# A change to a kernel

A Trainium2 kernel in raw Bass. Each change is traced through the code before it is run; then its result is given, and at the end why.

## The inputs

From the reference program:

~~~python
D_MODEL = 1024
BATCH = 1
SEQ = 256
DEPTH = 1
N_MEM = 256
EPS = 1e-6
NEG = -1e30
A_HEADS = 16
A_HEAD_DIM = 64
A_WIDTH = A_HEADS * A_HEAD_DIM
MOBA_BLOCK = 256
MOBA_TOPK = 3
MOBA_Q_CHUNK = 32
ROPE_THETA = 10000.0
B_HEADS = 8
B_KEY_DIM = 128
B_VAL_DIM = D_MODEL // B_HEADS
B_KEY_WIDTH = B_HEADS * B_KEY_DIM
B_VAL_WIDTH = B_HEADS * B_VAL_DIM
HGRN_CHUNK = 64
X_HEADS = 4
X_HEAD_DIM = D_MODEL // X_HEADS
FFN_HIDDEN = ((8 * D_MODEL + 3 * 256 - 1) // (3 * 256)) * 256
IN_WIDTHS = (A_WIDTH, A_WIDTH, A_WIDTH, B_KEY_WIDTH, B_KEY_WIDTH, B_VAL_WIDTH, B_VAL_WIDTH, D_MODEL, D_MODEL)
IN_WIDTH = A_WIDTH * 3 + B_KEY_WIDTH * 2 + B_VAL_WIDTH * 2 + D_MODEL * 2
DEPTH_2 = 2
CTX_LEN = 256
GRID_W = 64
N_MIXERS = 2
N_LAYERS_A = (DEPTH_2 + 1) // 2
N_LAYERS_B = DEPTH_2 // 2
BRANCH_WIDTH = D_MODEL
DA_HEAD_DIM = 64
DA_HEADS = BRANCH_WIDTH // (2 * DA_HEAD_DIM)
DA_QK_WIDTH = DA_HEADS * 2 * DA_HEAD_DIM
DA_IN_WIDTH = 2 * DA_QK_WIDTH + 2 * BRANCH_WIDTH
def setup_inputs(seed=0):
    out = dict(first_inputs(seed))
    for name, value in second_inputs(seed + 1).items():
        if name != "x":
            out[name + "_2"] = value
    return out
def setup_inputs(seed=0):
    import zlib
    import numpy as np
    out = dict(_drawn_inputs(seed))
    spreads = {}
    factors = {'norm_mix_g': 5.298,
     'hgrn_lb_logits': 2.695,
     'hgrn_norm_g': 7.691,
     'norm_x_g': 8.0,
     'norm_mem_g': 8.0,
     'norm_ffn_g': 3.948,
     'final_norm_g': 2.808,
     'ada_b_2': 2.678,
     'post_g_2': 2.721,
     'a_subln_g_2': 3.35,
     'b_qk_g_2': 8.0}
    for name, (base, spread) in spreads.items():
        noise = np.random.default_rng([zlib.crc32(name.encode()), seed]).standard_normal(out[name].shape)
        drawn = base * np.exp(spread * noise) if base else spread * noise
        out[name] = __import__('jax').numpy.asarray(drawn.astype(out[name].dtype))
    for name, factor in factors.items():
        out[name] = (out[name] * factor).astype(out[name].dtype)
    return out
~~~

## The kernel

This version passes the check below. Parts that the changes do not touch are left out, as marked.

~~~python
import math
from contextlib import ExitStack
import numpy as np
import concourse.bass as bass
from concourse import mybir
F32 = mybir.dt.float32
F32R = mybir.dt.float32r
I32 = mybir.dt.int32
U32 = mybir.dt.uint32
ALU = mybir.AluOpType
ACT = mybir.ActivationFunctionType
AX_X = mybir.AxisListType.X
P = 128
T = 256
D = 1024
DT = D // P
# ... lines 17 to 19 left out
FT = FFN // P
# ... lines 21 to 28 left out
LEVELS = 7
TWO_PI = 2 * math.pi
PI_A = 6.28125
PI_B = float(np.float32(int((TWO_PI - PI_A) * 2 ** 20) / 2 ** 20))
PI_C = TWO_PI - PI_A - PI_B
ROUND = 1.5 * 2 ** 23
PI_F = 3.1415925
# ... lines 36 to 43 left out
RAW, HL, LOOK = 7, 4, 3
NLIN = 3
def program(nc, dram, out_dram):
    ctx = ExitStack()
    with ctx:
        base = 16512
        SLAB = DT * T * 4
        at = [base]
# ... lines 52 to 66 left out
        rot = place("rot", [P, 2, 512])
# ... lines 68 to 70 left out
        rt = ms
        mhalf = place("mhalf", [P, 1])
        ident = place("ident", [P, P])
        ones = place("ones", [P, P])
        causal = place("causal", [P, 2 * P])
        hmask_at = at[0]
        hmask = place("hmask", [P, LEVELS, P], U32)
        tab2 = place("tab2", [P, 4, T], F32, hmask_at)
        cs1 = place("cs1", [P, 2, T])
        cols = place("cols", [P, NCOLS])
        ada = place("ada", [P, 48, 2])
        stat = place("stat", [P, 4, 4, 2])
# ... lines 83 to 86 left out
        xT = slab("xT", 0, [DT, T])
        XH, XL = slab("XH", 1, [DT, T], F32R), slab("XL", 2, [DT, T], F32R)
        Q, K = slab("Q", 3, [DT, T]), slab("K", 4, [DT, T])
# ... lines 90 to 106 left out
        FH, FL = slab("FH", 7, [FT, T], F32R), slab("FL", 10, [FT, T], F32R)
# ... lines 108 to 125 left out
        lin = [psum(f"lin{i}") for i in range(NLIN)]
# ... lines 127 to 139 left out
        pool_const = sem("pool_const")
        const_in, x_in, mem_in, x_again, ctx_in, tab_in = (sem(n) for n in
                                                            ("const_in", "x_in", "mem_in", "x_again", "ctx_in", "tab_in"))
        tables = sem("tables")
        tables_act = sem("tables_act")
# ... lines 145 to 147 left out
        ms_ready, rt_ready = sem("ms_ready"), sem("rt_ready")
        bc_ready, rstd_ready = sem("bc_ready"), sem("rstd_ready")
# ... lines 150 to 164 left out
        dve_chain, act_chain = sem("dve_chain"), sem("act_chain")
        stored = sem("stored")
        def col(name, i=0):
            return cols[:, COLS[name][0] + i:COLS[name][0] + i + 1]
# ... lines 169 to 171 left out
        steps = []
        tiles = []
        n_lin = [0]
# ... lines 175 to 184 left out
        def lin_step(stage, t, kts, feat, op, width, evac, kind="split", part=None):
# ... lines 186 to 208 left out
            pos = n_split[0]
# ... lines 210 to 247 left out
        def sq_step(N, k, src, K=DT, after=None, kind="sq"):
            s = new_sq(N, k, src, N["w"] // P, K)
            s["after"] = after
            s["pos"] = n_split[0]
            if kind == "sq":
                steps.append(("sq", s))
                return
            if k:
                steps.append(("sqmm", N["late"]))
            N["late"] = s
            steps.append(("sqa", s))
# ... lines 259 to 270 left out
        def gain_step(k, src, gain, H, L, after=None, pos=None):
# ... lines 272 to 275 left out
        def shift_step(N, layer, st, src, H, L, pos=None):
# ... lines 277 to 296 left out
        def rope_step(dst, halves, cos, sin, after_g=None, after_res=None):
            steps.append(("rope", {"r": n_rope[0], "dst": dst, "half": halves, "cos": cos, "sin": sin,
                                   "after_g": after_g, "after_res": after_res, "slot": len(rot_uses)}))
            n_rope[0] += 1
            rot_uses.append(("rope", n_rope[0]))
        ada_at = [0]
        def ada_some(k):
            for _ in range(k):
# ... lines 305 to 314 left out
                steps.append(("adamm", {"g": g, "k": kt, "pair": pair, "stream": pair[1]["i"] + 1}))
# ... lines 316 to 319 left out
        def attention(new_units, fill, fill_first=False):
# ... lines 321 to 337 left out
            for u in todo[0]["units"]:
                steps.append(("score_mm", u))
                steps.append(("score_exp", u))
            prev = None
            for j, cb in enumerate(todo):
                steps.append(("pscale", cb))
                nxt = todo[j + 1]["units"] if j + 1 < len(todo) else []
                for u in nxt:
                    steps.append(("score_mm", u))
                for u in nxt:
                    steps.append(("score_exp", u))
# ... lines 349 to 354 left out
                steps.append(("transp", cb))
# ... lines 356 to 359 left out
            steps.append(("values_out", prev))
        pvs = []
        NX = new_norm(D, T)
# ... lines 363 to 399 stand in the diff
            qh, kk_ = Q[r:r + 64, j, :], K[r:r + 64, j, :]
            u = {"segs": [(0, 128, causal[:, 128:256]), (128, 256, causal[:, :])], "scale": A_HD ** -0.5, "rt": None,
                 "mm": [(0, 128, qh[:, 0:128], kk_[:, 0:128], True, True),
# ... lines 403 to 405 left out
            return {"units": [u], "blocks": [(0, 0), (128, 128), (256, 256)], "out": (r, 64),
# ... lines 407 to 409 left out
                    "evac": ("split", [(AH[:, j, :], AL[:, j, :], slice(0, T))])}
        todo = [(n, t, ("R", d, NX), True) for n, d in (("q_b", qb), ("f_b", fb)) for t in range(8)]
        todo += [("i_b", t, ("tok", ib, t, NX), False) for t in range(0, 8, 2)]
        todo += [(n, t, ("R", d, NX), True) for n, d in (("og_b", og), ("g_a", ga), ("g_b", gb)) for t in range(8)]
        n_gates, filled, mixes = [0], [], []
        def gate_piece(a, fn):
            n_gates[0] += 1
            steps.append(("gates", {"g": n_lin[0] - 1, "a": a, "fn": fn}))
            return n_gates[0]
        def gate_pieces():
            while mixes:
                steps.append(("fmix", mixes.pop(0)))
            while filled:
                n, a, t = filled.pop(0)
# ... lines 424 to 426 left out
        def fill_w():
            gate_pieces()
            for _ in range(3):
                if todo:
                    n, t, ev, feat = todo.pop(0)
# ... lines 432 to 503 left out
        def residual(stage, op, kts, gain, H, L, beside=None, ada_each=0):
# ... lines 505 to 586 left out
        N5, _ = residual("ffn_out", operand(FH, FL), FT, None, None, None, ctx_norm, ada_each=1)
# ... lines 588 to 663 left out
        def fill_da():
            h, part = divmod(fills[0], 3)
# ... lines 666 to 753 left out
        late, roped_3 = None, []
# ... lines 755 to 762 left out
        for t in range(8):
            lin_step("q_3", t, DT, True, W3x, T, ("qk3", QB, ("qk_g", 0), q_norms[t]))
            finish(late)
            late = {"sq": lin_sq[0], "g": n_lin[0] - 1, "t": t}
# ... lines 767 to 769 left out
        for t in range(GQ_KV):
# ... lines 771 to 774 left out
            late = {"sq": lin_sq[0], "N": k_norms[t], "t": None}
# ... lines 776 to 782 left out
        for part in range(2):
# ... lines 784 to 809 left out
        def fill_gq():
            t, part = divmod(fills_3[0], 2)
# ... lines 812 to 859 left out
        def lin_done(eng, s):
            if s["part"] == 0:
                eng.wait_ge(half_done, s["half"])
            else:
                eng.wait_ge(w_used, s["pos"])
        def source_ready(eng, after, first):
            if after is None:
                eng.wait_ge(x_in, 16)
            elif after == "mem":
                eng.wait_ge(mem_in, 16)
            elif after == "ctx":
                eng.wait_ge(ctx_in, 16)
            elif after[0] == "hg":
                eng.wait_ge(hg_out, after[1])
            elif after[0] == "g":
                after_lin(eng, after[1])
            elif after[0] == "res":
                eng.wait_ge(res_ready, after[1])
            elif after[0] == "heads":
# ... lines 879 to 890 left out
        def rot_free(eng, slot):
            if slot >= 2:
# ... lines 893 to 895 left out
                elif kind == "z":
                    eng.wait_ge(gate_used, n)
                else:
                    eng.wait_ge(lin_out[n % NLIN], n // NLIN + 1)
        block = ctx.enter_context(nc.Block())
        @block.sync
# ... lines 902 to 910 stand in the diff
                    old = tiles[i - RAW]
                    if old["kind"] == "split":
                        sp.wait_ge(w_hi_ready, old["s"] + 1)
                        sp.wait_ge(w_lo_ready, old["s"] + 1)
                    else:
                        sp.wait_ge(ada_used, old["a"] + 1)
                n = tile["n"] * P
                sp.dma_start(raw[:, i % RAW, 0:n], dram[tile["stage"]][tile["t"], :, tile["k"] * P:tile["k"] * P + n])\
# ... lines 919 to 921 left out
            for k in range(0, DT, 2):
                sp.wait_ge(res_ready, last_res - DT + k + 2)
                sp.dma_start(out_dram[:, k:k + 2, :], X2[:, k:k + 2, :]).then_inc(stored, 16)
            sp.wait_ge(stored, 16 * DT // 2)
# ... lines 926 to 934 stand in the diff
            def linear(s):
                if "members" in s:
                    if s is s["members"][0]:
# ... lines 938 to 940 left out
                if "bc" in s:
                    bc(s["bc"])
            def begin(s):
                begun.append(s["g"])
                products(s, range(DT // 2))
            def products(s, ks):
                g = s["g"]
                bank = lin[g % NLIN]
# ... lines 949 to 1010 left out
            def side_by_side(members):
# ... lines 1012 to 1025 left out
                for k in range(DT):
# ... lines 1027 to 1030 left out
                    for s in members:
                        slot = s["pieces"][0]["s"] % HL
                        bank = lin[s["g"] % NLIN]
# ... lines 1034 to 1053 left out
            def adaturn(s):
# ... lines 1055 to 1057 left out
                for i in range(4):
                    last = nc.tensor.transpose(o_bank[:, i * P:(i + 1) * P], adaT[:, i * P:(i + 1) * P], ident[:, :])
                last.then_inc(ada_turned, 1)
            def sq(s):
                own, bank = s["N"]["own"], s["N"]["bank"]
                pe.wait_ge(sq2_ready if own else sq_ready, s["m"] + 1)
                c0 = s["N"].get("col", 0)
                if s["k"] == 0 and not c0:
                    if own:
                        pe.wait_ge(pt_ready, s["combos"])
                        pe.wait_ge(heads_out, s["groups"])
                        pe.wait_ge(exped, unit_gq)
                    pe.wait_ge(const_in, 80)
                    if s["n_rt"]:
# ... lines 1072 to 1077 stand in the diff
                                            stop=(s["k"] == s["K"] - 1 and tt == s["tts"] - 1))
                last.then_inc(sq2_used if own else sq_used, 1)
# ... lines 1080 to 1087 stand in the diff
                    last = nc.tensor.matmul(s["N"]["bank"][:, tt * P:(tt + 1) * P],
                                            rt[:, s["n"], tt:tt + 1].broadcast_to([P, P]), ident[:, :],
                                            start=True, stop=True)
                last.then_inc(bc_ready, 1)
            def score(u):
# ... lines 1093 to 1099 left out
                if i == unit_gq:
                    pe.wait_ge(rstd_ready, bc_gq)
                if "head" in u:
                    pe.wait_ge(roped, roped_2[u["head"]])
                elif "need_rope" in u:
# ... lines 1105 to 1107 left out
                elif "need_g" in u:
# ... lines 1109 to 1112 left out
            def transp(cb):
# ... lines 1114 to 1118 left out
                for c0, d0 in cb["blocks"]:
                    last = nc.tensor.transpose(pt_bank[:, d0:d0 + P], src[:, c0:c0 + P], ident[:, :])
# ... lines 1121 to 1157 left out
            def hvalues(s):
# ... lines 1159 to 1161 left out
                for h in range(4):
# ... lines 1163 to 1165 left out
                    v_ = [ib[:, i, hh * P:(hh + 1) * P] for i in range(2)]
                    nc.tensor.matmul(b[:, o:o + P], v_[0], probs[:, h // 2, o:o + P], start=True, stop=True)
                    nc.tensor.matmul(b[:, o + P:o + 2 * P], v_[0], probs[:, 2, h * P:(h + 1) * P], start=True, stop=False)
                    last = nc.tensor.matmul(b[:, o + P:o + 2 * P], v_[1], probs[:, h // 2, o + P:o + 2 * P],
# ... lines 1170 to 1176 stand in the diff
                    do[kind](s)
# ... lines 1178 to 1183 stand in the diff
                    pool.wait_ge(ms_ready, s["i"] + 1)
                    n, w = s["n"], s["tts"]
                    if "many" in s:
                        q = s["many"]
                        nc.gpsimd.tensor_tensor(rt[:, n:n + q, 0:w], ms[:, n:n + q, 0:w],
                                                mhalf[:, 0:1].unsqueeze(2).broadcast_to([P, q, w]), ALU.pow)\
                            .then_inc(rt_ready, 1)
                        continue
                    nc.gpsimd.tensor_tensor(rt[:, n, 0:w], ms[:, n, 0:w], mhalf[:, 0:1].broadcast_to([P, w]), ALU.pow)\
                        .then_inc(rt_ready, 1)
                if kind == "rope" and s["r"] < roped_a:
                    after_lin(pool, s["after_g"])
                    rot_free(pool, s["slot"])
                    for p0 in range(0, P, 2 * s["half"]):
                        h0, h1 = p0 + s["half"], p0 + 2 * s["half"]
                        ins = nc.gpsimd.tensor_copy(rot[h0:h1, s["slot"] % 2, 0:T], s["dst"][p0:h0, :])
                    ins.then_inc(rot_half, 1)
                if kind == "load_mem":
                    pool.wait_ge(sq_ready, DT)
                    pool.wait_ge(op_ready, DT)
                    pool.dma_start(memT[:, :, :], dram["memT"]).then_inc(mem_in, 16)
# ... lines 1205 to 1217 left out
                if kind == "load_again":
                    pool.wait_ge(hg_out, 4)
                    pool.dma_start(hres[:, :, :], dram["xT"]).then_inc(x_again, 16)
                    pool.dma_start(tab2[:, :, :], dram["tab2"]).then_inc(tab_in, 16)
                if kind == "load_ctx":
                    pool.wait_ge(w_used, w_out_pos)
                    pool.dma_start(silu_c[:, :, :], dram["c_cols"]).then_inc(c_in, 16)
                    pool.dma_start(XC[:, :, :], dram["ctxT"]).then_inc(ctx_in, 16)
                if kind == "hform" and s["r"] >= 2:
# ... lines 1227 to 1230 left out
                    w = 2 * half if i < 4 else half
                    nc.gpsimd.tensor_tensor(kd[:, :, 0:w], kv_[:, :, 0:w], Bv[:, :, 0:w], ALU.mult).then_inc(hg_k, 1)
        @block.scalar
        def _(act):
# ... lines 1235 to 1240 stand in the diff
                act.wait_ge(act_chain, chained[0])
            def split(upto, stream):
                for i in range(split_done[0], min(upto, len(splits))):
                    tile = splits[i]
                    if tile["i"] >= stream + RAW - 3:
                        return
                    landed(act, tile)
                    if i >= HL:
                        act.wait_ge(w_used, i - HL + 1)
# ... lines 1250 to 1258 stand in the diff
                scal.activation(lbt[:, 1:3, :], lbt[:, 1:3, :], ACT.Exp).then_inc(tables_act, 1)
            def silu_c_(s):
                act.wait_ge(c_in, 16)
                scal.activation(silu_c[:, :, :], silu_c[:, :, :], ACT.Silu).then_inc(c_ready, 1)
            def adaout(s):
# ... lines 1264 to 1266 left out
                scal.copy(adaT[:, :], ada_bank[s["g"]][:, :]).then_inc(ada_out, 1)
            def silu(s):
                if s["evac"][0] == "silu":
                    after_lin(act, s["g"])
                    r = rot[:, s["slot"] % 2, 0:s["w"]]
                    scal.activation(r, r, ACT.Silu).then_inc(silu_done, 1)
            def square(s, src, W):
                m = s["m"]
                if s["N"]["own"]:
                    if m >= 4:
                        act.wait_ge(sq2_used, m - 3)
                    scal.activation(sqr2[:, m % 4, 0:W], src, ACT.Square).then_inc(sq2_ready, 1)
# ... lines 1279 to 1281 left out
                dst = sqr[:, m % 2, 0:W]
                if len(src.shape) == 3:
                    dst = dst.rearrange("p (h t) -> p h t", h=src.shape[1])
                scal.activation(dst, src, ACT.Square).then_inc(sq_ready, 1)
            def sq(s):
                source_ready(act, s["after"], s["k"] == 0)
                square(s, s["src"], s["N"]["w"])
            def linear(s):
                g, ev, t, W = s["g"], s["evac"], s["t"], s["w"]
                bank = lin[g % NLIN]
                free = lin_out[g % NLIN]
                if ev[0] == "act":
                    lin_done(act, s)
                    scal.copy(ev[1][:, t, 0:W], bank[:, 0:W]).then_inc(free, 1)
                elif ev[0] == "tok":
                    lin_done(act, s)
                    cs = slice(t * P, (t + 2) * P)
                    if ev[3] is None:
                        a = 0 if s["part"] is None else 2 * s["part"]
                        scal.copy(ev[1][:, a:a + 2, cs], bank[:, :].rearrange("p (t n) -> p t n", t=2)).then_inc(free, 1)
                    else:
                        n = ev[3]["n"]
                        act.wait_ge(rt_ready, ev[3]["rti"] + 1)
                        for tt in range(2) if s["part"] is None else [s["part"]]:
# ... lines 1306 to 1310 left out
                elif ev[0] == "zgate":
                    lin_done(act, s)
                    rot_free(act, s["slot"])
                    scal.activation(rot[:, s["slot"] % 2, 0:W], bank[:, 0:W], ACT.Silu).then_inc(free, 1)
                elif ev[0] == "qk3":
                    lin_done(act, s)
                    square(s["sq"], bank[:, 0:W], W)
                    scal.activation(ev[1][:, t, 0:W], bank[:, 0:W], ACT.Copy, scale=col(*ev[2])).then_inc(free, 1)
            def zgate(s):
                after_lin(act, s["g"])
                rot_free(act, s["slot"])
                if "heads" in s:
                    scal.activation(rot[:, s["slot"] % 2, 0:s["w"]], s["raw"][:, s["t"], :], ACT.Tanh, scale=0.5).then_inc(silu_2, 1)
                else:
                    scal.activation(rot[:, s["slot"] % 2, 0:s["w"]], s["raw"][:, s["t"], :], ACT.Silu).then_inc(silu_2, 1)
            def gates_(s):
                after_lin(act, s["g"])
                if s["fn"] == "silu":
                    scal.activation(s["a"], s["a"], ACT.Silu).then_inc(gates_ready, 1)
                else:
                    scal.activation(s["a"], s["a"], ACT.Tanh, scale=0.5).then_inc(gates_ready, 1)
            def gain(s):
                act.wait_ge(cols_in, 16)
                source_ready(act, "mem" if s["gain"] == "norm_mem" else s["after"], s["k"] == 0)
                if s["pos"]:
                    act.wait_ge(w_used, s["pos"])
                scal.activation(s["H"], s["src"], ACT.Copy, scale=col(s["gain"], s["k"])).then_inc(op_hi, 1)
            def shift(s):
                if s["pos"]:
                    act.wait_ge(w_used, s["pos"])
                for k in range(s["k0"], s["k0"] + 2):
                    act.wait_ge(u_ready, s["u0"] + k + 1)
                    scal.activation(s["H"][:, s["st"], k, :], probs[:, k % 2, 0:T], ACT.Identity,
                                    bias=ada[:, 24 * s["layer"] + k, s["st"]:s["st"] + 1]).then_inc(op_hi, 1)
            def rope(s):
# ... lines 1346 to 1351 left out
                for p0 in range(0, P, 2 * hf):
                    ins = scal.mul(rot[p0:p0 + hf, r % 2, 0:T], s["dst"][p0 + hf:p0 + 2 * hf, :], -1.0)
                    if s["r"] >= roped_a:
                        ins = scal.copy(rot[p0 + hf:p0 + 2 * hf, r % 2, 0:T], s["dst"][p0:p0 + hf, :])
                ins.then_inc(rot_ready, 1)
            def score(u):
# ... lines 1358 to 1361 left out
                for j, (c0, w, mask) in enumerate(u["segs"]):
                    dst = probs[:, i % 4, c0:c0 + w]
                    ins = scal.activation(dst, dst if mask is not None else u["bank"][:, c0:c0 + w], ACT.Exp,
                                          bias=stat[:, 0, i % 4, j:j + 1],
                                          scale=u["scale"] if u["rt"] is None else stat[:, 3, i % 4, 0:1],
                                          accum_out=stat[:, 1, i % 4, j:j + 1])
                ins.then_inc(exped, 1)
            def transp(cb):
# ... lines 1370 to 1372 left out
                for src, dst, cs in cb["copies"]:
                    src = pt_bank[:, src]
                    if cs is not None:
                        dst = dst[:, cb["c"] % 2, cs]
                    else:
                        src = src.rearrange("p (a n) -> p a n", a=dst.shape[1])
                    scal.copy(dst, src).then_inc(pt_ready, 1)
            def hvalues(s):
                for j in range(2):
                    act.wait_ge(hg_pv, 2 * s["grp"] + j + 1)
# ... lines 1383 to 1389 stand in the diff
            for kind, s in steps:
                if kind == "lin":
                    for tile in s["pieces"]:
                        split(pos + LOOK, tile["i"])
                        pos += tile["kind"] == "split"
                        stream = tile["i"] + 1
# ... lines 1396 to 1402 stand in the diff
                    do[kind](s)
        @block.vector
        def _(dve):
            chained = [0]
            split_done = [0]
            vec = nc.vector
            def chain(ins):
                chained[0] += 1
                ins.then_inc(dve_chain, 1)
                dve.wait_ge(dve_chain, chained[0])
            def split(upto, stream):
                for i in range(split_done[0], min(upto, len(splits))):
                    tile = splits[i]
                    if tile["i"] >= stream + RAW - 3:
                        return
                    landed(dve, tile)
                    dve.wait_ge(w_hi_ready, i + 1)
                    if i >= HL:
                        dve.wait_ge(w_used, i - HL + 1)
                    n = tile["n"] * P
# ... lines 1423 to 1444 stand in the diff
                l0 = cols[:, COLS["lb"][0]:COLS["lb"][0] + 8]
                l1 = cols[:, COLS["lb"][0] + 8:COLS["lb"][0] + 16]
# ... lines 1447 to 1452 stand in the diff
                chain(vec.tensor_mul(lbt[:, 0, :], lbt[:, 0, :], lbt[:, 1, :]))
                chain(vec.tensor_scalar(lbt[:, 3, :], lbt[:, 0, :], -0.5, 0.5, ALU.mult, ALU.add))
                chain(vec.tensor_scalar(lbt[:, 1, :], lbt[:, 0, :], 0.5, 0.5, ALU.mult, ALU.add))
                chain(vec.tensor_sub(lamt[:, 4:5], lamt[:, 3:4], lamt[:, 2:3]))
                vec.tensor_scalar(lamt[:, 4:5], lamt[:, 4:5], -LAM_INIT, None, ALU.add).then_inc(tables, 1)
# ... lines 1458 to 1460 left out
            def r_of(N, w):
                dve.wait_ge(rstd_ready, N["r"] + 1)
                return rstd[:, N["r"] % 2, 0:w]
            def linear(s):
                if not s["later"]:
                    evacuate(s)
            def evacuate(s):
                if "bc" in s:
                    bc(s["bc"])
                g, ev, t, W = s["g"], s["evac"], s["t"], s["w"]
                bank = lin[g % NLIN]
# ... lines 1472 to 1477 left out
                elif ev[0] == "silu":
                    rot_free(dve, s["slot"])
                    vec.tensor_mul(rot[:, s["slot"] % 2, 0:W], bank[:, 0:W], r_of(ev[2], W)).then_inc(free, 1)
                elif ev[0] == "up":
                    dve.wait_ge(silu_done, s["gate"])
                    r = rot[:, (s["slot"] - 1) % 2, 0:W]
# ... lines 1484 to 1486 left out
                elif ev[0] == "zgate":
                    O_, H, L = ev[1:]
                    after_lin(dve, g)
                    r = rot[:, s["slot"] % 2, 0:W]
                    chain(vec.tensor_mul(r, r, O_[:, t, 0:W]))
                    two_parts(H[:, t, :], L[:, t, :], r).then_inc(gate_used, 1)
                elif ev[0] == "gate_a":
                    dve.wait_ge(gates_ready, ab_gates)
                    vec.scalar_tensor_tensor(ga[:, t, :], ga[:, t, :], 1.0, bank[:, 0:W], ALU.add, ALU.mult).then_inc(free, 1)
                elif ev[0] == "gate_b":
                    chain(vec.scalar_tensor_tensor(gb[:, t, :], gb[:, t, :], 1.0, bank[:, 0:W], ALU.add, ALU.mult))
                    chain(vec.tensor_add(gb[:, t, :], gb[:, t, :], ga[:, t, :]))
                    chain(vec.tensor_scalar(GH[:, t, :], gb[:, t, :], 0.5, None, ALU.mult))
                    vec.scalar_tensor_tensor(GL[:, t, :], gb[:, t, :], 0.5, GH[:, t, :].bitcast(F32),
                                             ALU.mult, ALU.subtract).then_inc(free, 1)
# ... lines 1502 to 1514 left out
            def rt_(s):
                w = s["tts"]
                dve.wait_ge(sq2_used if s["N"]["own"] else sq_used, s["N"]["m"])
                if "many" in s:
                    q = s["many"]
                    sums = s["N"]["bank"][:, 0:2 * w * q].rearrange("p (q t two) -> p q t two", t=w, two=2)[:, :, :, 0]
                    vec.tensor_scalar(ms[:, s["n"]:s["n"] + q, 0:w], sums, s["N"]["inv"], EPS, ALU.mult, ALU.add)\
                        .then_inc(ms_ready, 1)
                    return
                sums = s["N"]["bank"][:, 0:2 * w].rearrange("p (t two) -> p t two", two=2)[:, :, 0]
                vec.tensor_scalar(ms[:, s["n"], 0:w], sums, s["N"]["inv"], EPS, ALU.mult, ALU.add).then_inc(ms_ready, 1)
            def bc(s):
                N = s["N"]
                dve.wait_ge(bc_ready, s["r"] + 1)
                vec.tensor_copy(rstd[:, s["r"] % 2, 0:s["w"]], N["bank"][:, 0:s["w"]]).then_inc(rstd_ready, 1)
            def cosr(s):
                dve.wait_ge(tables_act, 1)
                r = rstd[:, 0, 0:T]
                dve.wait_ge(rstd_ready, 1)
                vec.tensor_mul(cs1[:, 0, :], cs1[:, 0, :], r)
                chain(vec.tensor_mul(cs1[:, 1, :], cs1[:, 1, :], r))
            def gain(s):
# ... lines 1537 to 1539 left out
            def shift(s):
                r = r_of(s["N"], T)
                j0, st = 24 * s["layer"], s["st"]
                if s["pos"]:
                    dve.wait_ge(w_used, s["pos"])
# ... lines 1545 to 1552 left out
                for k in range(k0, k0 + (3 if k0 == DT - 2 else 2)):
                    if k < DT:
                        if k >= 2:
                            dve.wait_ge(op_ready, s["op0"] + k - 1)
                        vec.scalar_tensor_tensor(probs[:, k % 2, 0:T], s["src"][:, k, :], coef[:, 0, k:k + 1], r,
                                                 ALU.mult, ALU.mult).then_inc(u_ready, 1)
# ... lines 1559 to 1586 left out
            def final(s):
# ... lines 1588 to 1590 left out
                vec.scalar_tensor_tensor(X2[:, k, :], hres[:, k, :], col("final", k), r_of(s["N"], T), ALU.mult,
                                         ALU.mult).then_inc(res_ready, 1)
            def headn(s):
                w = s["N"]["w"]
                r = r_of(s["N"], w)
                if s["gain"] is None:
                    after_lin(dve, s["g"])
                    vec.tensor_mul(s["dst"], s["dst"], r).then_inc(res_ready, 1)
                else:
                    dve.wait_ge(heads_out, s["heads"])
                    vec.scalar_tensor_tensor(s["dst"], s["dst"], lamt[:, 5:6], r, ALU.mult, ALU.mult)\
# ... lines 1602 to 1616 left out
            def rope(s):
# ... lines 1618 to 1623 left out
                vec.tensor_mul(s["dst"], s["dst"], s["cos"])
                chain(vec.tensor_mul(r, r, s["sin"]))
                vec.tensor_add(s["dst"], s["dst"], r).then_inc(roped, 1)
            def score(u):
# ... lines 1628 to 1642 left out
                if u["rt"] is None:
                    vec.tensor_scalar(m, m, -u["scale"], None, ALU.mult).then_inc(maxed, 1)
                else:
                    dve.wait_ge(rt_ready, seen_rt_q)
                    vec.tensor_scalar(stat[:, 3, i % 4, 0:1], u["rt"], u["scale"], None, ALU.mult)
                    vec.tensor_scalar(m, m, -u["scale"], u["rt"], ALU.mult, ALU.mult).then_inc(maxed, 1)
# ... lines 1649 to 1692 left out
            def hform(s):
# ... lines 1694 to 1700 left out
                if r == 0:
                    dve.wait_ge(gates_ready, q_gates)
                    vec.tensor_scalar(qk[i % 2][:, 0, :, :], qb[:, hs, :], sc, None, ALU.mult).then_inc(hg_qk, 1)
# ... lines 1704 to 1710 left out
                vec.scalar_tensor_tensor(qd[:, :, lo:2 * half], qv[:, :, lo:2 * half], sc, Fv[:, :, lo:2 * half],
                                         ALU.mult, ALU.mult).then_inc(hg_qk, 1)
# ... lines 1713 to 1725 left out
            def htake(s):
# ... lines 1727 to 1733 left out
                for j in range(2):
                    if r <= LEVELS:
                        m = hmask[:, r - 1:r, :] if r else ident[:, :].bitcast(U32).rearrange("p (a n) -> p a n", a=1)
                        m = m.broadcast_to([P, 4, P])
                        ins = vec.copy_predicated(probs[:, j, :].rearrange("p (a n) -> p a n", n=P), m,
                                                  banks[j][:, :].rearrange("p (a n) -> p a n", n=P))
                    else:
# ... lines 1741 to 1747 stand in the diff
            pos = stream = 0
            for kind, s in steps:
                if kind == "lin":
                    for tile in s["pieces"]:
                        split(pos + LOOK, tile["i"])
                        pos += tile["kind"] == "split"
                        stream = tile["i"] + 1
# ... lines 1755 to 1761 stand in the diff
                    do[kind](s)
def tiled(w):
    k, n = w.shape
    return np.ascontiguousarray(w.reshape(k // P, P, n // P, P).transpose(2, 1, 0, 3).reshape(n // P, P, k))
def feature_major(x):
    return np.ascontiguousarray(x.T.reshape(DT, P, -1).transpose(1, 0, 2))
def constants():
    p = np.arange(P)
    f32 = np.float32
    causal = np.zeros((P, 2 * P), f32)
    causal[:, P:] = np.where(p[None, :] > p[:, None], f32(NEG), f32(0))
# ... lines 1773 to 1780 left out
    for j, hd in ((0, DA_HD), (2, GQ_HD)):
        axis = hd // 2
        fr = np.power(f32(10000.0), -np.arange(0, axis, 2, dtype=f32) / f32(axis)).astype(f32)
        ang = np.concatenate([(tok // 64).astype(f32)[:, None] * fr, (tok % 64).astype(f32)[:, None] * fr], -1)
        ang = ang[:, p % (hd // 2)].T
        tab[:, j], tab[:, j + 1] = np.cos(ang), np.sin(ang)
    return {"causal": causal, "hmask": masks, "tab2": tab, "ident": np.eye(P, dtype=f32), "ones": np.ones((P, P), f32),
            "invfreq": inv[p % 32]}
def kernel(**inputs):
# ... lines 1790 to 1793 left out
    vec = np.zeros((P, NCOLS), np.float32)
    def put(name, rows):
        at, n = COLS[name]
# ... lines 1797 to 1804 left out
    put("invfreq", const.pop("invfreq").reshape(1, P))
    arrays = dict(const)
    arrays["cols"] = vec
    arrays["positions"] = np.ascontiguousarray(np.broadcast_to(a["positions"].reshape(1, T).astype(np.int32), (P, T)))
# ... lines 1809 to 1813 left out
        at = 0
# ... lines 1815 to 1831 left out
    dram = {n: nc.dram_tensor(f"in_{n}", v.shape, mybir.dt.from_np(v.dtype), kind="ExternalInput").ap()
# ... lines 1833 to 1838 left out
~~~

## The check

Each version is built for the chip and then run in the instruction-level simulator with its race detector on. The run must end, and the outputs must be finite and agree with the reference within bounds. A version can fail by a data race, a semaphore race, a deadlock, NaN or inf, wrong values, a read of memory that it has not written, or a refusal by the build. The simulator fills memory that was never written with NaN and refuses most reads of bytes that still belong to an earlier tile.

## Change 1, to the kernel above

~~~diff
--- before.py
+++ after.py
@@ -363,37 +363,50 @@
         ops = []
         for k in range(DT):
             gain_step(k, xT[:, k, :], "norm_mix", XH[:, k, :], XL[:, k, :])
+            steps[-1][1]["look"] = (0, 0, 0, 1, 1, 1, 2, 2)[k]
             ops.append(n_op[0])
-        for k in range(DT):
-            sq_step(NX, k, xT[:, k, :])
         XW = operand(XH, XL, ops=ops)
         def feat8(stage, op, evac, width=T, kts=DT, fill=None):
             for t in range(8):
                 lin_step(stage, t, kts, True, op, width, evac)
                 if fill:
                     fill(t)
+        to_rope = []
+        def rope_some(k):
+            for _ in range(min(k, len(to_rope))):
+                dst, g = to_rope.pop(0)
+                rope_step(dst, 32, cs1[:, 0, :], cs1[:, 1, :], g)
         for t in range(8):
             lin_step("q_a", t, DT, True, XW, T, ("act", Q))
-            if t == 0:
+            to_rope.append((Q[:, t, :], n_lin[0] - 1))
+            if t < 4:
+                for k in (2 * t, 2 * t + 1):
+                    sq_step(NX, k, xT[:, k, :], DT, None, "late")
+            elif t == 4:
                 rt_step(NX)
-                steps.append(("setup", {}))
-            elif t == 1:
+            elif t == 6:
                 bc_step(NX)
-            elif t == 2:
+            if t in (1, 2, 3):
+                steps.append(("angles", {"part": t - 1}))
+            elif t == 5:
+                steps.append(("sines", {}))
+            elif t == 7:
                 steps.append(("cosr", {}))
-                for j in range(3):
-                    rope_step(Q[:, j, :], 32, cs1[:, 0, :], cs1[:, 1, :], n_lin[0] - 1)
-            else:
-                rope_step(Q[:, t, :], 32, cs1[:, 0, :], cs1[:, 1, :], n_lin[0] - 1)
         steps.append(("load_mem", {}))
         for t in range(8):
+            rope_some(1 if t < 3 else 2)
             lin_step("k_a", t, DT, True, XW, T, ("act", K))
-            if t:
-                rope_step(K[:, t - 1, :], 32, cs1[:, 0, :], cs1[:, 1, :], n_lin[0] - 2)
+            to_rope.append((K[:, t, :], n_lin[0] - 1))
         for t in range(0, 8, 2):
+            rope_some(1)
             lin_step("v_a", t, DT, False, XW, T, ("tok", V, t, NX))
             if t == 0:
-                rope_step(K[:, 7, :], 32, cs1[:, 0, :], cs1[:, 1, :], n_lin[0] - 2)
+                steps.append(("lam_in", {}))
+            elif t == 2:
+                steps.append(("lam_exp", {}))
+            elif t == 4:
+                steps.append(("lam_out", {}))
+        rope_some(len(to_rope))
         roped_a = n_rope[0]
         def head_a(h):
             j, r = h // 2, 64 * (h % 2)
@@ -902,9 +915,6 @@
         def _(sp):
             sp.dma_start(cols[:, :], dram["cols"]).then_inc(cols_in, 16)
             sp.dma_start(xT[:, :, :], dram["xT"]).then_inc(x_in, 16)
-            for name, dst in (("positions", rot[:, 0, 0:T].bitcast(I32)), ("ident", ident[:, :]),
-                              ("ones", ones[:, :]), ("causal", causal[:, :]), ("hmask", hmask[:, :, :])):
-                sp.dma_start(dst, dram[name]).then_inc(const_in, 16)
             def load(tile):
                 i = tile["i"]
                 if i >= RAW:
@@ -926,9 +936,9 @@
         @block.tensor
         def _(pe):
             seen_op = []
-            def setup(s):
+            def lam_exp(s):
                 pe.wait_ge(tables, 2)
-                pe.wait_ge(ms_ready, 1)
+                pe.wait_ge(rstd_ready, 1)
                 nc.tensor.matmul(sum_bank[:, 0:2], ones[0:64, :], lamt[0:64, 0:2], start=True, stop=True)\
                     .then_inc(tables_pe, 1)
             begun = []
@@ -1072,6 +1082,8 @@
                         pe.wait_ge(ms_ready, s["n_rt"])
                     if s["n_bc"]:
                         pe.wait_ge(rstd_ready, s["n_bc"])
+                    if s["m"] and not own:
+                        pe.wait_ge(tables_act, 2)
                 for tt in range(s["tts"]):
                     src = sqr2[:, s["m"] % 4, tt * P:(tt + 1) * P] if own else sqr[:, s["m"] % 2, tt * P:(tt + 1) * P]
                     last = nc.tensor.matmul(bank[:, c0 + 2 * tt:c0 + 2 * tt + 2], src, ones[:, 0:2], start=(s["k"] == 0 and tt == 0),
@@ -1080,8 +1092,6 @@
             def bc(s):
                 pe.wait_ge(rt_ready, s["N"]["rti"] + 1)
                 pe.wait_ge(ms_ready, s["n_rt"])
-                if s["r"] == 0:
-                    pe.wait_ge(tables_act, 2)
                 if s["n_bc"]:
                     pe.wait_ge(rstd_ready, s["n_bc"])
                 for tt in range(s["tts"]):
@@ -1170,7 +1180,7 @@
                                             start=False, stop=True)
                     if h % 2:
                         last.then_inc(hg_pv, 1)
-            do = {"setup": setup, "lin": linear, "begin": begin, "sq": sq, "sqmm": sq, "bc": bc, "score_mm": score, "transp": transp,
+            do = {"lam_exp": lam_exp, "lin": linear, "begin": begin, "sq": sq, "sqmm": sq, "bc": bc, "score_mm": score, "transp": transp,
                   "values": values, "hform": hform, "hvalues": hvalues, "adamm": adamm, "adaturn": adaturn}
             for kind, s in steps:
                 if kind in do:
@@ -1178,6 +1188,9 @@
         @block.gpsimd
         def _(pool):
             nc.gpsimd.memset(mhalf[:, :], -0.5).then_inc(pool_const, 1)
+            for name, dst in (("ones", ones[:, :]), ("positions", rot[:, 0, 0:T].bitcast(I32)), ("ident", ident[:, :]),
+                              ("causal", causal[:, :]), ("hmask", hmask[:, :, :])):
+                pool.dma_start(dst, dram[name]).then_inc(const_in, 16)
             pool.wait_ge(pool_const, 1)
             for kind, s in steps:
                 if kind == "rt":
@@ -1235,6 +1248,9 @@
             chained = [0]
             split_done = [0]
             scal = nc.scalar
+            act.wait_ge(pool_const, 1)
+            scal.copy(stat[:, 0, 0, 0:1], mhalf[:, :]).then_inc(act_chain, 1)
+            chained[0] = 1
             def chain(ins):
                 chained[0] += 1
                 ins.then_inc(act_chain, 1)
@@ -1250,9 +1266,10 @@
                     n = tile["n"] * P
                     scal.copy(w_hi[:, i % HL, 0:n], raw[:, tile["i"] % RAW, 0:n]).then_inc(w_hi_ready, 1)
                     split_done[0] = i + 1
-            def setup(s):
+            def sines(s):
                 act.wait_ge(tables, 1)
                 scal.activation(cs1[:, :, :], cs1[:, :, :], ACT.Sin).then_inc(tables_act, 1)
+            def lam_exp(s):
                 act.wait_ge(tables_pe, 1)
                 scal.activation(lamt[:, 2:4], sum_bank[:, 0:2], ACT.Exp).then_inc(tables_act, 1)
                 act.wait_ge(tables, 4)
@@ -1383,7 +1400,7 @@
                     a = 4 * s["grp"] + 2 * j
                     scal.copy(qb[:, a:a + 2, :], sc_bank[j][:, :].rearrange("p (h t) -> p h t", h=2))\
                         .then_inc(hg_out, 1)
-            do = {"setup": setup, "lin": linear, "sq": sq, "sqa": sq, "gain": gain, "shift": shift, "score_exp": score,
+            do = {"sines": sines, "lam_exp": lam_exp, "lin": linear, "sq": sq, "sqa": sq, "gain": gain, "shift": shift, "score_exp": score,
                   "transp": transp, "rope": rope, "gates": gates_, "hvalues": hvalues,
                   "silu_c": silu_c_, "adaout": adaout, "zgate": zgate, "evac": silu}
             pos = stream = 0
@@ -1396,7 +1413,7 @@
                 elif kind == "ahead":
                     split(pos + LOOK, stream)
                 else:
-                    split(pos + LOOK - 1, stream)
+                    split(pos + s.get("look", LOOK - 1), stream)
                     if kind == "adamm":
                         stream = s["stream"]
                 if kind in do:
@@ -1423,22 +1440,26 @@
                     vec.tensor_sub(w_lo[:, i % HL, 0:n], raw[:, tile["i"] % RAW, 0:n],
                                    w_hi[:, i % HL, 0:n].bitcast(F32)).then_inc(w_lo_ready, 1)
                     split_done[0] = i + 1
-            def setup(s):
-                dve.wait_ge(const_in, 80)
+            def angles(s):
+                if s["part"] == 0:
+                    dve.wait_ge(const_in, 80)
+                    chain(vec.tensor_copy(cs1[:, 0, :], rot[:, 0, 0:T].bitcast(I32)))
+                    chain(vec.tensor_scalar(rot[:, 1, 0:T], cs1[:, 0, :], col("invfreq"), None, ALU.mult))
+                    return
+                j = s["part"] - 1
+                ang, turns, dst = rot[:, 1, 0:T], rot[:, 1, T:2 * T], cs1[:, j, :]
+                chain(vec.tensor_scalar(turns, ang, 1 / TWO_PI, 0.0 if j else 0.25, ALU.mult, ALU.add))
+                chain(vec.tensor_scalar(turns, turns, ROUND, -ROUND, ALU.add, ALU.add))
+                chain(vec.scalar_tensor_tensor(dst, turns, -PI_A, ang, ALU.mult, ALU.add))
+                chain(vec.scalar_tensor_tensor(dst, turns, -PI_B, dst, ALU.mult, ALU.add))
+                chain(vec.scalar_tensor_tensor(dst, turns, -PI_C, dst, ALU.mult, ALU.add))
+                if j == 0:
+                    chain(vec.tensor_scalar(dst, dst, math.pi / 2, None, ALU.add))
+                    chain(vec.tensor_scalar(dst, dst, PI_F, -PI_F, ALU.min, ALU.max))
+                else:
+                    vec.tensor_scalar(dst, dst, PI_F, -PI_F, ALU.min, ALU.max).then_inc(tables, 1)
+            def lam_in(s):
                 vec.tensor_scalar(lamt[:, 5:6], col("subln"), 1.0 - LAM_INIT, None, ALU.mult)
-                chain(vec.tensor_copy(cs1[:, 0, :], rot[:, 0, 0:T].bitcast(I32)))
-                chain(vec.tensor_scalar(rot[:, 1, 0:T], cs1[:, 0, :], col("invfreq"), None, ALU.mult))
-                for j, shift in ((0, 0.25), (1, 0.0)):
-                    ang, turns, dst = rot[:, 1, 0:T], rot[:, 1, T:2 * T], cs1[:, j, :]
-                    chain(vec.tensor_scalar(turns, ang, 1 / TWO_PI, shift, ALU.mult, ALU.add))
-                    chain(vec.tensor_scalar(turns, turns, ROUND, -ROUND, ALU.add, ALU.add))
-                    chain(vec.scalar_tensor_tensor(dst, turns, -PI_A, ang, ALU.mult, ALU.add))
-                    chain(vec.scalar_tensor_tensor(dst, turns, -PI_B, dst, ALU.mult, ALU.add))
-                    chain(vec.scalar_tensor_tensor(dst, turns, -PI_C, dst, ALU.mult, ALU.add))
-                    if j == 0:
-                        chain(vec.tensor_scalar(dst, dst, math.pi / 2, None, ALU.add))
-                    chain(vec.tensor_scalar(dst, dst, PI_F, -PI_F, ALU.min, ALU.max)) if j == 0 else \
-                        vec.tensor_scalar(dst, dst, PI_F, -PI_F, ALU.min, ALU.max).then_inc(tables, 1)
                 lam0 = COLS["lam"][0]
                 lp = cols[0:64, lam0:lam0 + 4].rearrange("p (a b) -> p a b", b=2)
                 vec.tensor_tensor(lamt[0:64, 0:2], lp[:, :, 0], lp[:, :, 1], ALU.mult).then_inc(tables, 1)
@@ -1447,6 +1468,7 @@
                 chain(vec.tensor_tensor(lbt[:, 0, :], l0, l1, ALU.max))
                 vec.tensor_sub(lbt[:, 1, :], l0, lbt[:, 0, :]).then_inc(tables, 1)
                 vec.tensor_sub(lbt[:, 2, :], l1, lbt[:, 0, :]).then_inc(tables, 1)
+            def lam_out(s):
                 dve.wait_ge(tables_act, 3)
                 chain(vec.tensor_add(lbt[:, 0, :], lbt[:, 1, :], lbt[:, 2, :]))
                 chain(vec.reciprocal(lbt[:, 0, :], lbt[:, 0, :]))
@@ -1741,7 +1763,7 @@
                         ins = vec.tensor_copy(probs[:, 2, 2 * j * P:(2 * j + 2) * P].rearrange("p (a n) -> p a n", n=P),
                                               banks[j][:, :].rearrange("p (a n) -> p a n", n=2 * P)[:, :, 0:P])
                 ins.then_inc(hg_taken, 1)
-            do = {"setup": setup, "lin": linear, "rt": rt_, "bc": bc, "cosr": cosr, "gain": gain, "shift": shift,
+            do = {"angles": angles, "lam_in": lam_in, "lam_out": lam_out, "lin": linear, "rt": rt_, "bc": bc, "cosr": cosr, "gain": gain, "shift": shift,
                   "post": post, "final": final, "headn": headn, "hgate": hgate, "score_exp": score, "pscale": prob,
                   "values_out": values, "rope": rope, "hprep": hprep, "fmix": fmix, "hform": hform, "htake": htake, "evac": evacuate,
                   "adaturn": adaput, "zgate": zgate}
@@ -1755,7 +1777,7 @@
                 elif kind == "ahead":
                     split(pos + LOOK, stream)
                 else:
-                    split(pos + LOOK - 1, stream)
+                    split(pos + s.get("look", LOOK - 1), stream)
                     if kind == "adamm":
                         stream = s["stream"]
                 if kind in do:
~~~

### Trace

1. Hunks in order.
- Steps, 363: gain steps get "look"; the NX squares move into the q_a loop as kind "late"; rt at t=4, bc at t=6; "setup" becomes angles (t=1,2,3), sines (t=5) and lam_in, lam_exp, lam_out, which follow v_a t=0,2,4; cosr moves to t=7; ropes are queued in `to_rope`.
- Sync: the five `const_in` DMAs go.
- PE `lam_exp`: waits `tables` 2, `rstd_ready` 1; writes `sum_bank[:, 0:2]`.
- PE `sq`: adds `tables_act` ≥ 2 when `s["m"] and not own`.
- PE `bc`: drops `tables_act` ≥ 2.
- Pool: issues the five DMAs onto `const_in`.
- ACT: new copy `mhalf` → `stat[:, 0, 0, 0:1]` on `act_chain`; setup split into `sines`, `lam_exp`; "look" in `split`.
- DVE: `angles`, `lam_in`, `lam_out`; "look" in `split`.

2. The new wait in PE `sq`. The lines are `if s["k"] == 0 and not c0:` and, nested in it at the indentation of `if s["n_bc"]:`, `if s["m"] and not own: pe.wait_ge(tables_act, 2)`. The value 2 comes from ACT `lam_exp`, after v_a t=2. Could the NX sum matmuls wait on it and close a cycle? For NX, k=0 is the first square of the kernel; ACT's `square` uses `sqr[:, m % 2]` and PE waits `sq_ready` ≥ `m + 1`, so m counts from 0 and the first square has m=0. For k=1..7 the test `s["k"] == 0` is false. NX never takes the wait. Later norms come after v_a in `steps`, behind PE `lam_exp`, whose Exp needs only `tables_pe` 1 and `sines`. No cycle forms.

3. The "late" squares. t=0: ("sqa",0), then ("sqmm",0), ("sqa",1). t=1: sqmm1, sqa2, sqmm2, sqa3. t=3: sqmm5, sqa6, sqmm6, sqa7. sqmm7 is still held in `N["late"]` when `rt_step(NX)` runs at t=4. DVE `rt_` waits `sq_used` ≥ `N["m"]`, so sqmm7 must be issued. `rt_step` is left out; `sq_step` of the passing code stores the last square for a later flush, and the flush line is not printed.

4. Semaphore counts. `tables`: angles part 2 gives 1; `lam_in` gives 2 (lamt product), 3, 4 (lbt); `lam_out` gives 5. All on DVE, in the same order as before. `tables_act`: Sin 1, Exp of `sum_bank` 2, Exp of `lbt` 3. Waits: `sines` ≥ 1, PE ≥ 2, ACT ≥ 4, `cosr` on `tables_act` 1, `lam_out` on 3. Each value has one producer.

5. `sum_bank` reuse. PE `lam_exp` overwrites columns 0:2. If NX's bank is `sum_bank`, its last reader is DVE `bc`, `vec.tensor_copy(rstd..., N["bank"]...).then_inc(rstd_ready, 1)`; `pe.wait_ge(rstd_ready, 1)` covers it, and `rt_` finished earlier through `ms_ready` → `rt_ready` → `bc_ready`. The bc matmul at t=6 now precedes `lam_exp`, so the removed wait guarded nothing there. The next writer, a k=0 sum matmul, waits `tables_act` 2, which is the Exp reading the bank. Closed.

6. Constants on the Pool queue. Five DMAs of 16 give 80; every printed wait is for the full 80. DVE part 0 waits 80 before reading positions; PE waits 80 at sqmm0, before `ones`, and PE's later `ident` readers follow it. No cast is involved: `positions` lands in `.bitcast(I32)`. The memset's `pool_const` is waited at 1 by Pool and ACT.

7. `col("invfreq")` in part 0. `angles` has no `cols_in` wait, nor had `setup`. DVE's gain steps precede it; their bodies are left out, ACT's `gain` waits `cols_in` 16.

8. New ACT copy. SBUF `[P,1]` fp32 to `stat[:, 0, 0, 0:1]`, after `act.wait_ge(pool_const, 1)`; operands are legal. `chained[0] = 1` matches its one increment, so a first `chain` would wait for 2. Is DVE's later write of the score maximum into `stat` ordered after it? DVE waits on `w_hi_ready` from ACT copies issued after this one. The Trainium skill's PSUM page states that ScalarE's queue is strict FIFO. The first score comes after v_a, many ACT semaphores later. A write-after-write race here is unlikely.

9. `rot` between angles and ropes. Part 0 reads `rot[:, 0, 0:T]`; parts 1 and 2 use `rot[:, 1, :]`. Part 1 ends in a `chain`; part 2 ends with `then_inc(tables, 1)`, the previous ops chained. The first rope writes slot 0 from Pool and ACT with `rot_free` skipped, since `if slot >= 2`. What orders it after DVE's reads? Rope 0 carries `after_g` = g of q_a t=0 only. Previously `after_g` was q_a t=2.

10. Rope 0 on Pool. Program order: rt (at t=4), load_mem, rope 0. The rt step waits `ms_ready` 1, from DVE `rt_`, which is placed at t=4, after angles parts 0..2 (t=1,2,3) on DVE. Every read of `rot` in angles is an instruction followed by `chain`, so DVE had waited for each before issuing `rt_`; the last unchained op touches only `cs1`. Pool's `wait_ge(ms_ready, 1)` therefore orders ropes 0 and 1 after those reads.

11. Rope 0 on ACT. `sines` at t=5 waits `tables` 1, the last angles op, and ACT's ropes come after it. Slot 0 and slot 1 writes are ordered.

12. `cs1`. Sin waits `tables` 1; `cosr` waits `tables_act` 1 and `rstd_ready` 1 (bc at t=6, DVE order before cosr at t=7). DVE ropes follow `cosr`, whose last op is chained as in the earlier form.

13. Rope counts. Queue after q_a: 8. k_a loop pops 1,1,1,2,2,2,2,2 = 13: Q0..Q7, then K0..K4. Queue length before each pop: 8,8,8,8,7,6,5,4; at t=5 Q7 and K0, at t=7 K3 and K4, each already appended. v_a pops K5, K6, K7, then none. Total 16, order Q then K unchanged, each `after_g` its own linear, earlier in `steps`. `roped_a` is 16 again. The slots alternate with `r % 2` equal to `slot % 2`.

14. "look" on gain steps. `split(pos + 0..2)` only delays splits; each q_a lin step calls `split(pos + LOOK, ...)` before its evacuation. ACT order for t=0: gains, lin 0 (wait PE), sqa0, sqa1. PE: lin 0, sqmm0, lin 1, sqmm1. sqa2 needs `sq_used` from sqmm0, and the splits for lin 1 are issued at or before lin 1 on ACT. All waits point to earlier steps. DVE part 0 blocks on `const_in`, which depends on nothing. v_a's `tok` evacuation waits `rt_ready`, produced at t=4.

15. `lamt`, `lbt`. `lam_out` writes `lbt[:, 1, :]` after `tables_act` 3; their readers come in attention and later, after these steps.

16. Weighing. No printed line yields a certain fault. The riskiest new access is the Pool write of `rot` slots 0 and 1 by the first ropes, closed by `pool.wait_ge(ms_ready, s["i"] + 1)`, and on ACT by `act.wait_ge(tables, 1)`. The flush of sqmm7 and the unwaited `stat` copy remain as possible faults. The forecast is a pass.

Verdict before the run: it passes the check (chance of passing: 72 in 100).

### Result

The version failed with a data race.

~~~text
RaceCondition: Serialization hazard (Pool instruction with Q7 core 2 writing SBUF partitions 32-47 then Pool instruction with Q7 core 0 writing SBUF partitions 32-47): the earlier instruction is Pool instruction #12 and engine Pool is only synchronized with Pool instructions through #5 when the current instruction issues; two Q7 cores both reading, or both writing, the same 16 SBUF partitions at the same time can corrupt data and hang the Pool engine (seen on trn2 hardware). Make the Pool engine wait for the earlier instruction's completion before it issues the current one.
Earlier instruction:
I-10720 :  PL TensorTensor wait:S[ms_ready]>=1 out=[dt.float32@ms_57_set:[[160, 128], [1, 2]]] in=[dt.float32@ms_57_set:[[160, 128], [1, 2]], dt.float32@mhalf_58_set:[[1, 128], [0, 2]]] op=AluOpType.pow  update:S[rt_ready]++1
Current instruction:
I-10725 :  PL TensorCopy wait:S[lin_out0]>=1 out=[dt.float32@rot_54_set+32768:[[1024, 32], [1, 256]]] in=[dt.float32@Q_74_set:[[2048, 32], [1, 256]]] 
~~~

## Trying a fix

The message names two Pool writes to partitions 32-47. The pow of `rt` writes `ms` over 128 partitions, so core 2 serves 32-47. The rope's `tensor_copy` starts at offset 32768 = 32 * 1024, partition 32, so core 0 serves them there. Pool's program order does not make core 0 wait for core 2. Formerly the first rope's `after_g` was q_a t=2; that linear followed the bc of t=1 on PE, which waits `rt_ready`, so `after_lin` also covered the pow. The change queues `to_rope.append((Q[:, t, :], n_lin[0] - 1))`: rope 0 waits only for q_a t=0, issued before the pow. A repair must make Pool wait for its own pow. Waiting on `rt_ready` in the rope branch keeps the new step order; only NX's rt precedes these ropes, so 1 suffices.

~~~diff
--- before.py
+++ after.py
@@ -1206,4 +1206,5 @@
                         .then_inc(rt_ready, 1)
                 if kind == "rope" and s["r"] < roped_a:
+                    pool.wait_ge(rt_ready, 1)
                     after_lin(pool, s["after_g"])
                     rot_free(pool, s["slot"])
~~~

The pow increments `rt_ready` on completion and stands earlier on Pool, so the wait of 1 must be met and orders all its cores before every rope copy. Later increments come from Pool after the wait, so no count can race. The opposite order, copies then the next pow, is likely closed by DVE's rope preceding its next `rt_`. The remaining risk is a fault that this one hid, in the moved setup or the new `stat` copy. Chance of passing: 80 in 100.

The patched version passed the check.

The pass confirms that Pool's missing wait for its own `pow` was the only fault the check met; the patched version was not run on a chip. The patch cures it and gives up only the overlap of the first copy with the `pow`. The wait stands before all 16 ropes, and after rope 0 it adds no order. The order from the copies to the next `pow` rests partly on left-out lines of DVE's `rope`, as the forecast's "likely" says.

## Why change 1 failed

The check's rule, as its message gives it: when two Q7 cores would both read or both write the same 16 partitions in two Pool instructions, Pool must wait for the earlier one's completion before it issues the later. The two writes here are in different tensors, `ms` and `rot`. Before the change PE's `pe.wait_ge(rt_ready, s["N"]["rti"] + 1)` in `bc`, ahead of q_a t=2, carried that completion to the copy. On trn2 the overlap has been seen to corrupt data and hang the engine; whether the cores meet depends on timing.

The trace in hindsight. Step 9 saw the weakened wait: "Rope 0 carries `after_g` = g of q_a t=0 only. Previously `after_g` was q_a t=2." It asked only about DVE's reads of `rot`. Step 10 listed "Program order: rt (at t=4), load_mem, rope 0" and used the rt step's `ms_ready` wait, but never asked whether the `pow` had completed when the copy issued. Tracing what the old wait implied would have shown the lost ordering. Step 16 named the right access as the riskiest, but closed it with a wait that orders it after DVE's reads and not after the `pow`.

The counts in steps 4, 6 and 13 recount correctly. The two residual doubts, the sqmm7 flush and the `stat` copy, are untouched by the repair, and the patched version passed the check with both in place.

To carry over. When a change weakens or moves the wait in front of a Pool compute instruction, list everything the old wait implied transitively. Check that Pool still waits, directly or through other engines, for the completion of every earlier Pool instruction in which a different Q7 core reads the same 16 partitions that this one reads, or writes the same 16 that this one writes, whatever the tensors.
